# A change to a kernel

A Trainium2 kernel in raw Bass. Each change is traced through the code before it is run; then its result is given, and at the end why.

## The inputs

From the reference program:

~~~python
D_MODEL = 1024
BATCH = 1
SEQ = 1024
DEPTH = 2
DEC_BATCH = 8
DEC_SEQ = 1
PAST_LEN = 1024
PAGE_SIZE = 128
N_A_LAYERS = DEPTH // 2
N_B_LAYERS = DEPTH - N_A_LAYERS
D_RNN = D_MODEL
LRU_HEADS = 8
LRU_BLOCK = D_RNN // LRU_HEADS
LRU_CONV_W = 4
LRU_C = 8.0
N_HEADS = 16
HEAD_DIM = 64
N_KV_HEADS = 4
GROUP = N_HEADS // N_KV_HEADS
Q_WIDTH = N_HEADS * HEAD_DIM
L_CMP = 32
D_CMP = 16
CMP_HIDDEN = 128
L_SEL = 64
TOP_N = 8
WINDOW = 512
Q_BLOCK = 128
ROT_DIM = HEAD_DIM // 4
ROPE_THETA = 500000.0
N_KV_SLOTS = 4
D_FF = 3 * D_MODEL
FFN_CONV_W = 3
N_MOD = 6
EPS = 1e-6
NEG_INF = -1e30
FORCED_SCORE = 1e6
kernel_name = 'hawk_nsa_yoco_decode_step'
~~~

The reference program's inputs, by name, type and shape:

~~~text
x_prompt: float32 [1, 1024, 1024]
x_sample: float32 [8, 1, 1024]
c_prompt: float32 [1, 1024]
c_sample: float32 [8, 1024]
cache_nsa_kv: float32 [80, 128, 4, 4, 64]
page_table: int32 [8, 8]
state_nsa_win: float32 [8, 512, 2, 4, 64]
state_lru_h: float32 [1, 8, 1024]
state_lru_conv: float32 [1, 8, 3, 1024]
state_ffn_conv: float32 [2, 8, 2, 6144]
w_mod: float32 [2, 1024, 6144]
b_mod: float32 [2, 6144]
g_norm: float32 [2, 4, 1024]
w_lru_in: float32 [1, 1024, 2048]
b_lru_in: float32 [1, 2048]
w_lru_conv: float32 [1, 4, 1024]
b_lru_conv: float32 [1, 1024]
w_lru_gate: float32 [1, 2, 8, 128, 128]
b_lru_gate: float32 [1, 2, 1024]
lru_lambda: float32 [1, 1024]
w_lru_out: float32 [1, 1024, 1024]
g_kv: float32 [1024]
w_mod_kv: float32 [1024, 2048]
b_mod_kv: float32 [2048]
w_kv: float32 [1024, 1536]
pe_cmp: float32 [2, 32, 64]
w_cmp1: float32 [2, 2048, 128]
b_cmp1: float32 [2, 128]
w_cmp2: float32 [2, 128, 64]
w_nsa_qg: float32 [1, 1024, 1072]
w_nsa_out: float32 [1, 1024, 1024]
w_ffn_in: float32 [2, 1024, 6144]
w_ffn_conv: float32 [2, 3, 6144]
b_ffn_conv: float32 [2, 6144]
w_ffn_out: float32 [2, 3072, 1024]
~~~

## The kernel

This version passes the check below. Parts that the changes do not touch are left out, as marked.

~~~python
import numpy as np
import concourse.bass as bass
from concourse import mybir
F32 = mybir.dt.float32
F32R = mybir.dt.float32r
I32 = mybir.dt.int32
ALU = mybir.AluOpType
ACT = mybir.ActivationFunctionType
AXX = mybir.AxisListType.X
ds = bass.ds
P = 128
D = 1024
KT = D // P
# ... lines 14 to 16 left out
NCH = 3
CH = TOK // NCH
NC = 1 + NS
# ... lines 20 to 23 left out
PAIRS = 4
# ... lines 25 to 64 left out
def build(nc, a, o):
    base = 16512
    at = [base]
    def sb(name, shape, dt=F32, offset=None):
        size = 4 * int(np.prod(shape[1:]))
        if offset is None:
            offset = at[0]
            at[0] += (size + 31) // 32 * 32
        return nc.alloc_sbuf_tensor_at(name, shape, dt, offset=offset).ap()
# ... lines 74 to 78 left out
    w_raw = [sb(f"w_raw{i}", [P, 1024]) for i in range(2)]
    w_hi = [sb(f"w_hi{i}", [P, 1024], F32R) for i in range(2)]
    w_lo = [sb(f"w_lo{i}", [P, 1024], F32R) for i in range(2)]
    modT = sb("modT", [P, 112, NC])
    vec = sb("vec", [P, NV])
    spots = {"ident": at[0]}
    ident = sb("ident", [P, P])
    spots["rms"] = at[0]
    rms = sb("rms", [P, TOK])
    spots["cos"] = at[0]
    cosT = sb("cosT", [P, TOK])
    sinT = sb("sinT", [P, TOK])
    ts = sb("ts", [P, KT, NS])
    misc = sb("misc", [P, 8])
    deps, zero, one = misc[:, 0:1], misc[:, 1:2], misc[:, 2:3]
    ones = one.broadcast_to([P, P])
    mark, dmark, pmark = misc[0:1, 3:4], misc[0:1, 4:5], misc[0:1, 5:6]
    k_new = sb("k_new", [P, 2, 2, NS])
    spots["v_new"] = at[0]
    v_new = sb("v_new", [NS, 2, 256])
# ... lines 99 to 105 stand in the diff
    rst = sb("rst", [P, KT + 1], offset=spots["v_new"] + 1664)
    assert at[0] <= 229368, at[0]
    def view(name, region, shape, dt=F32, at_byte=0):
        assert at_byte + 4 * int(np.prod(shape[1:])) <= REG * 5
        return sb(name, shape, dt, offset=reg[region] + at_byte)
# ... lines 111 to 121 left out
    OS = [view("o_lo", 2, [P, KT, TOK], F32R), view("o_hi", 3, [P, KT, TOK], F32R)]
# ... lines 123 to 127 left out
    G = [view("g_hi", 1, [P, PAIRS, TOK], F32R), view("g_lo", 1, [P, PAIRS, TOK], F32R, REG // 2)]
# ... lines 129 to 142 left out
    def kvbuf(name, shape, dt, off):
        return view(name, 0, shape, dt, off)
    K2 = [kvbuf("k2_k", [P, 8, 4, 64], F32, 0), kvbuf("k2_v", [P, 8, 4, 64], F32, 8192)]
    KH = [kvbuf("k_sel", [P, 2, NPR], F32, 16384), kvbuf("k_win", [P, 2, NPR], F32, 24576)]
    VT = [kvbuf("v_sel", [P, QT, 256], F32, 49152), kvbuf("v_win", [P, QT, 256], F32, 57344)]
    kb = [kvbuf(f"kb{i}", [P, WIDE], F32, 33024 + 4192 * i) for i in range(2)]
    kx = kvbuf("kx", [P, WIDE], F32, 33024 + 2 * 4192)
    perm = kvbuf("perm", [P, P], F32, 65536)
    aw = [wbase]
    def awbuf(name, shape, dt=F32):
        ap = sb(name, shape, dt, offset=aw[0])
# ... lines 154 to 156 left out
    selm = awbuf("selm", [P, 4, QT, 16])
    gtok = awbuf("gtok", [P, QT, 48])
    gsmp = awbuf("gsmp", [NS, 48])
    wmask = awbuf("wmask", [P, 640])
# ... lines 161 to 167 stand in the diff
    RING = 32
    ring = [kvbuf(f"ring{h}", [P, RING * P], F32, 32768 * h) for h in range(2)]
    pbuf = [kvbuf(f"pbuf{i}", [P, NPR], F32, 4096 * i) for i in range(2)]
    C = pack([("w1k", [P, 16, P], F32), ("w1v", [P, 16, P], F32), ("w2", [P, 2, 64], F32), ("pe", [P, 64], F32),
# ... lines 172 to 174 left out
              ("cm", [P, 8], F32), ("cs", [P, 8], F32), ("ct", [P, 4, P], F32)], 3)
    C["b1c"] = misc[:, 6:8]
    OC = view("oc", 2, [P, KT, TOK])
# ... lines 178 to 205 left out
    sw1v = sb("sw1v", [P, 16, P], offset=aw0 + 16384)
    qpad = [qp0, qp1]
    shid = sb("shid", [P, 2, 4, 64], offset=aw0)
    s_w = sb("s_w", [P, 513], offset=aw0 + 3776 + 2 * 8192)
    PA = nc.alloc_psum_tensor("PA", [P, NCH, 512], F32).ap()
    PB = nc.alloc_psum_tensor("PB", [P, NCH, 512], F32).ap()
    both = nc.alloc_psum_tensor("PCD", [P, 2, 512], F32).ap()
    PC, PD = both[:, 0, :], both[:, 1, :]
    PS = [PA, PB]
    S = {}
    def sem(n):
        if n not in S:
            S[n] = nc.alloc_semaphore(n)
        return S[n]
# ... lines 220 to 224 left out
        return modT[:, PLACE[slot] * KT + c, 0:1]
    def mrows(slot):
        return modT[:, PLACE[slot] * KT:(PLACE[slot] + 1) * KT, :]
    def msamp(slot):
# ... lines 229 to 244 stand in the diff
        rows_of(pe, n * 16 + 16, PC)
        if p == 0 and isinstance(c, int) and c == 0:
            return
# ... lines 248 to 265 stand in the diff
        g = 64 if slot == 13 else (4 * (slot // 6) + {1: 0, 2: 1, 4: 2, 5: 3}[slot % 6]) * KT
        dve.scalar_tensor_tensor(m, m, 0.0 if slot % 6 in (2, 5) else 1.0, vb("g_norm", g, KT, NC), ALU.add, ALU.mult)
        dve.drain()
    def mod_load(sp, p, tiles=mt):
        after(sp, sem("md_rows"), p)
        t = p * 2 + FIRST
        src = a["mw"][t:t + 2] if isinstance(p, int) else a["mw"][ds(t, 2)]
        sp.dma_start(tiles, src.rearrange("t p n -> p t n")).then_inc(sem("mt_in"), 16)
# ... lines 274 to 280 left out
    def v(name, c):
        if isinstance(c, int):
            return vec[:, VC[name] + c:VC[name] + c + 1]
        return vec[:, ds(c + VC[name], 1)]
    def vb(name, c, n, inner):
        return vec[:, VC[name] + c:VC[name] + c + n].unsqueeze(2).broadcast_to([P, n, inner])
# ... lines 287 to 296 left out
    def square(act, n, k, src):
# ... lines 298 to 300 left out
        act.activation(c3(out) if src.ndim == 3 else out, src, ACT.Square).then_inc(sem("nsq_ready"), 1)
# ... lines 302 to 309 left out
    def stats(pe, n, evicted):
        warm(pe, PC, {1: 12, 3: 26, 5: 12, 7: 16}[n])
        pe.wait_ge(*evicted)
# ... lines 313 to 319 left out
        if n < 7:
            after(pe, sem("md_add"), 9 if n == 1 else 0)
# ... lines 322 to 335 left out
    def ffn_act(act, l):
        E0, D0, t0 = FFN_EV[l], FFN_DONE[l], (T_FFN0, T_FFN1)[l]
        act.wait_ge(sem("x_spill"), (64, 192)[l])
        def pair(c, p, mod):
            n = c * PAIRS + (p + FT * l)
            for b, u in enumerate(("ua", "ub")):
                if p == 0:
                    act.wait_ge(sem("tile_done"), c * 16 + (D0 + b + 1) - 8 * (0 if isinstance(c, int) and c == 0 else 1))
# ... lines 344 to 348 left out
                act.activation(c3(F[u][:, 2:2 + WIDE]), PS[(D0 + b) % 2][:, :, 0:CW], ACT.Copy).then_inc(sem("ev_act"), 1)
# ... lines 350 to 353 left out
        def first_sums():
            for n in range(KT):
                act.wait_ge(sem("tile_done"), D0 + 10 + n + 1)
                act.activation(c3(O0[:, n, :]), PS[(D0 + n) % 2][:, :, 0:CH], ACT.Copy).then_inc(sem("sum_out"), 1)
# ... lines 358 to 366 left out
    def ffn_dve(dve, l):
# ... lines 368 to 387 left out
        def conv(c, p, n, f):
            for b, (u, z) in enumerate(((F["ua"], F["za"]), (F["ub"], F["zb"]))):
# ... lines 390 to 393 left out
                if last:
# ... lines 395 to 399 left out
                    dve.tensor_tensor(u[:, 2 + 2 * CW:2 + TOK], ps[:, 2, 0:TOK - 2 * CW], rms[:, 2 * CW:TOK],
                                      ALU.mult).then_inc(sem("ev_act"), 1)
                    dve.drain()
                else:
                    dve.wait_ge(sem("ev_act"), (c * 8 + (FFN_EV[l] + 2 * p + b + 1)))
# ... lines 405 to 430 left out
        def last_gated(p, n, f):
            dve.wait_ge(sem("gelu_ready"), n + 1)
            for i in range(NCH):
                cs = slice(i * CH, (i + 1) * CH)
# ... lines 435 to 444 left out
                dve.tensor_tensor(G[1][:, p, cs], F["g32"][:, cs], G[0][:, p, cs].bitcast(F32),
                                  ALU.subtract).then_inc(sem("g_third" if i < NCH - 1 else "g_ready"), 1)
        def sums_out(c, first):
            for n in range(KT):
                dve.wait_ge(sem("tile_done"), c * 16 + (D0 + 10 + n + 1 if not (first == "last") else D0 + 8 + n + 1))
                ps = PS[(D0 + n) % 2][:, :, 0:CH]
                dst = c3(O0[:, n, :])
                dve.tensor_tensor(dst, dst, ps, ALU.add).then_inc(sem("sum_out"), 1)
# ... lines 453 to 456 left out
        def chunk(c):
            for p in range(PAIRS):
                n = c * PAIRS + (p + FT * l)
                f = c * PAIRS + p
                conv(c, p, n, f)
                if p == 0 and not (isinstance(c, int) and c < 2):
                    sums_out(c - 1, False)
                elif p == 0 and c == 1:
                    dve.wait_ge(sem("tile_done"), D0 + 10 + KT)
                if isinstance(c, int) and c == CHUNKS - 1 and p == PAIRS - 1:
                    last_gated(p, n, f)
# ... lines 468 to 474 stand in the diff
            chunk(c)
        chunk(CHUNKS - 1)
        if l == 0:
            prepare(dve, 5)
# ... lines 479 to 482 left out
    def ffn_pe(pe, tile, norm_tiles, l):
        t0 = (T_FFN0, T_FFN1)[l]
        E0, V0, D0 = FFN_EV[l], 48 * l, FFN_DONE[l]
        def products(ws, ps, acts, k, w0, first, last):
            whi, wlo = w_hi[ws], w_lo[ws]
            for n, (w, x) in enumerate(((whi, acts[0]), (whi, acts[1]), (wlo, acts[0]))):
                for c in range(NCH):
                    mm = pe.matmul(PS[ps][:, c, 0:CH], w[:, w0:w0 + P], x[:, k, c * CH:(c + 1) * CH],
                                   start=(first and n == 0), stop=(last and n == 2))
            return mm
        def up(c, p, w, ws=None):
            for b in range(2):
                pe.wait_ge(sem("w_split"), w + b + 1)
                if p == 1 and not (isinstance(c, int) and c == 0):
                    pe.wait_ge(sem("sum_out"), c * 8 + (V0 + b - 1))
                else:
                    pe.wait_ge(sem("ev_act"), c * 8 + (E0 + 2 * p + b - 1))
                tile(None, ws if ws and b == 0 else (t0 + b) % 2, (D0 + b) % 2, HB, width=CW)
        def down(c, w, last_chunk=False):
            if last_chunk:
                pe.wait_ge(sem("w_split"), w + 1)
                pe.wait_ge(sem("g_ready"), c * PAIRS + (3 + FT * l))
                for b in range(2):
                    pe.wait_ge(sem("ev_act"), c * 8 + (E0 + b + 7))
# ... lines 507 to 510 left out
                for i in range(NCH):
                    if i < NCH - 1:
                        pe.wait_ge(sem("g_third"), 2 * l + i + 1)
                    else:
                        pe.wait_ge(sem("g_ready"), c * PAIRS + (4 + FT * l))
# ... lines 516 to 521 left out
            else:
                pe.wait_ge(sem("g_ready"), c * PAIRS + (PAIRS + FT * l))
            for d in range(1 if last_chunk else 0, 4):
                pe.wait_ge(sem("w_split"), w + d + 1)
                for b in range(2):
                    if d == 0:
                        pe.wait_ge(sem("ev_act"), c * 8 + (E0 + b + 9))
                    else:
                        pe.wait_ge(sem("sum_out"), c * 8 + (V0 + 2 * d + b - 1))
                    tile(None, (t0 + d) % 2, (D0 + b) % 2, G, K=PAIRS, kw=256, off=b * P)
        for p in range(PAIRS):
# ... lines 533 to 540 left out
        def chunk(c, mod):
# ... lines 542 to 546 left out
            for p in range(1, PAIRS):
                up(c, p, w + 4 + 2 * p)
                if mod:
                    ffn_mod(pe, c, p)
# ... lines 551 to 557 stand in the diff
    VAL = (6, 7, 10, 11)
    KV_EV, KV_DONE = 72, 120
    def aux_uses():
        use, at_use = {}, 0
# ... lines 562 to 567 left out
    PCD = [PC, PD]
    def kv_act(act):
# ... lines 570 to 575 left out
        for n in range(12):
# ... lines 577 to 584 left out
            act.activation(c3(kb[n % 2]), PS[n % 2][:, :, 0:CW], ACT.Copy).then_inc(sem("ev_act"), 1)
# ... lines 586 to 595 left out
    def kv_pe(pe, tile, norm_tiles, first_tiles):
# ... lines 597 to 613 left out
        for n in range(2, 12):
            pe.wait_ge(sem("w_split"), T_KV + n + 1)
            pe.wait_ge(sem("ev_act"), KV_EV + n - 1)
# ... lines 617 to 625 left out
    def kv_dve(dve):
        dve.tensor_copy(csil2, csil)
        dve.tensor_copy(fold2, fold).then_inc(sem("csil_kept"), 1)
        dve.drain()
        dve.wait_ge(sem("rms_out"), 2)
        def scaled(n):
            k = kb[n % 2]
            dve.wait_ge(sem("ev_act"), KV_EV + n + 1)
# ... lines 634 to 638 left out
        def used(n):
            kind, t = n // 2, n % 2
            if kind < 2:
                for half in range(2):
                    for par in range(2):
                        src = kb[n % 2][half * 64:half * 64 + 64, 0:NPR].rearrange("p (n m two) -> p m n two", m=8, two=2)
                        cp = dve.tensor_copy(K2[kind][par * 64:par * 64 + 64, :, 2 * t + half, :], src[:, :, :, par])
                cp.then_inc(sem("kb_used"), 1)
            elif n in ROT:
# ... lines 648 to 651 left out
                for c in range(3):
                    u = USE[n] + c
                    dve.wait_ge(sem("aux_done"), u + 1)
                    cs = slice(c * CH, (c + 1) * CH)
                    dve.tensor_tensor(kx[:, cs], PCD[u % 2][:, 0:CH], sinT[:, cs], ALU.mult).then_inc(sem("aux_used"), 1)
# ... lines 657 to 662 left out
            else:
# ... lines 664 to 671 left out
                dve.tensor_copy(v_new[0:NS, b, t * P:(t + 1) * P], PCD[u % 2][0:NS, 0:P]).then_inc(sem("aux_used"), 1)
# ... lines 673 to 724 left out
    def norm_act(act, n, x_done, scale):
# ... lines 726 to 735 left out
        act.activation(rms[:, NPR:TOK], PD[:, 0:NS], ACT.Sqrt, bias=deps).then_inc(sem("sqrt_done"), 1)
        act.wait_ge(sem("rms_spread2"), n // 2)
        act.activation(rms[:, 0:512], PC, ACT.Copy)
        act.activation(rms[:, 512:1024], PD, ACT.Copy).then_inc(sem("rms_out"), 1)
    Q_EV, Q_DONE = 84, 132
    def q_pe(pe, tile):
        for n in range(2, 9):
            pe.wait_ge(sem("w_split"), T_Q + n + 1)
            pe.wait_ge(sem("ev_act"), Q_EV + n - 1)
            tile(None, n % 2, n % 2, HB, width=CW, freed="q_free" if n == 8 else None)
    def gates_pe(pe):
# ... lines 747 to 749 left out
        pe.transpose(PD[0:NS, 0:48], rms[0:48, NPR:TOK], ident[0:48, 0:48]).then_inc(sem("gt_done"), 1)
    def q_rows(n):
        return XQ[:, n * TOK:n * TOK + WIDE] if n < 8 else kx
    def q_act(act):
        act.wait_ge(sem("x_spill"), 128)
        for n in range(9):
            act.wait_ge(sem("tile_done"), Q_DONE + n + 1)
            after(act, sem("q_scaled"), n)
            act.activation(c3(q_rows(n)), PS[n % 2][:, :, 0:CW], ACT.Copy).then_inc(sem("ev_act"), 1)
# ... lines 759 to 763 left out
        act.activation(flat(C["ct"])[:, 0:2 * P], PC[:, 0:2 * P], ACT.Copy).then_inc(sem("cmp_hidden"), 1)
    def q_dve(dve):
        for n in range(9):
            q = q_rows(n)
            dve.wait_ge(sem("ev_act"), Q_EV + n + 1)
# ... lines 769 to 780 left out
        dve.tensor_tensor(C["b1c"], PD[:, 64:66], vec[:, VC["b_cmp1"]:VC["b_cmp1"] + 2], ALU.add).then_inc(sem("cmp_ready"), 1)
        dve.wait_ge(sem("gt_done"), 1)
        dve.tensor_scalar(flat(gtok), PC[:, 0:QT * 48], 0.5, 0.5, ALU.mult, ALU.add)
        dve.tensor_scalar(gsmp, PD[0:NS, 0:48], 0.5, 0.5, ALU.mult, ALU.add).then_inc(sem("gates_ready"), 1)
# ... lines 785 to 798 left out
    def stage_c_pe(pe):
# ... lines 800 to 807 left out
        pe.wait_ge(sem("ev_act"), Q_EV + 8)
        compress_pe(pe, 0, 0, 16).then_inc(sem("cmp_mm"), 1)
        pe.wait_ge(sem("cmp_hidden"), 1)
        for kv in range(2):
            mm = pe.matmul(PD[:, 64 + kv:65 + kv], flat(C["ct"])[:, kv * P:(kv + 1) * P], fold2[:, 0:1], start=True, stop=True,
                           skip_group_check=True)
# ... lines 814 to 817 left out
        pe.wait_ge(sem("ev_act"), Q_EV + 9)
# ... lines 819 to 838 left out
        for half in range(2):
            for t in range(2):
                mm = pe.matmul(PB[64 * half:64 * half + 63, 2, t * 64:(t + 1) * 64], C["hid"][:, 1, 2 * t + half, 0:63],
                               C["w2"][:, 1, :], start=True, stop=True, skip_group_check=True)
        mm.then_inc(sem("cmp_mm"), 1)
        for u in range(16):
# ... lines 845 to 853 left out
            for r in range(4):
                mm = pe.transpose(PB[:, u % 2, r * P:(r + 1) * P], pbuf[u % 2][:, 512 + r * P:512 + (r + 1) * P], ident)
            mm.then_inc(sem("ctr_done"), 1)
            pe.wait_ge(sem("md_ev"), 32 + u)
            rows_of(pe, 16 * (u // 2 + 1), PA[:, 2, :], csil2, mt2[u % 2], f"mt2_in{u % 2}")
# ... lines 859 to 871 stand in the diff
        act.wait_ge(sem("cmp_ready"), 1)
        act.activation(C["hid"][:, 0, :, 0:63], hidden(PB[:, 0, :]), ACT.Gelu_apprx_tanh,
                       bias=C["b1c"][:, 0:1]).then_inc(sem("cmp_hidden"), 1)
        act.wait_ge(sem("cmp_mm"), 5)
        act.activation(C["hid"][:, 1, :, 0:63], hidden(PB[:, 1, :]), ACT.Gelu_apprx_tanh,
                       bias=C["b1c"][:, 1:2]).then_inc(sem("cmp_hidden"), 1)
# ... lines 878 to 883 left out
        for u in range(16):
# ... lines 885 to 889 left out
            act.activation(flat(C["ct"]), PB[:, u % 2, :], ACT.Copy).then_inc(sem("ct_ready"), 1)
            row_out(act, 32 + u, PA[:, 2, :], mr2)
            act.wait_ge(sem("oc_mm"), u + 1)
            act.activation(OC[:, t * 4:t * 4 + 4, i * P:(i + 1) * P], PCD[u % 2].rearrange("p (r n) -> p r n", n=P),
                           ACT.Copy).then_inc(sem("oc_done"), 1)
# ... lines 895 to 900 left out
    def select_blocks(dve, im, out, top, im2, n, rows=P):
# ... lines 902 to 927 left out
    def stage_c_dve(dve):
# ... lines 929 to 960 left out
        for u in range(16):
# ... lines 962 to 971 left out
            dve.tensor_reduce(C["cs"], s3, AXX, ALU.add)
# ... lines 973 to 976 left out
                dve.tensor_scalar(C["cs"], C["cs"], 1e-30, None, ALU.max)
# ... lines 978 to 982 left out
            dve.tensor_tensor(s3, s3, bn(C["cs"], i), ALU.mult).then_inc(sem("pc_done"), 1)
# ... lines 984 to 986 left out
            if u == 0:
                dve.wait_ge(sem("cmp_mm"), 6)
                for half in range(2):
                    vs = slice(64 * half, 64 * half + 63)
                    cp = dve.tensor_copy(C["vc"][vs, :, 64 * half:64 * half + 64],
                                         PB[vs, 2, 0:128].rearrange("p (t n) -> p t n", n=64))
# ... lines 993 to 1009 left out
                rotate_dve(dve, u - 1, 1)
            if u in (3, 7, 11):
                rank_four(dve, t, i - 3)
# ... lines 1013 to 1022 stand in the diff
        if step == 0:
            dve.wait_ge(sem("qpk_in"), 16 * (4 + 2 * t))
            dve.tensor_tensor(qpk, qpk, cosT, ALU.mult)
# ... lines 1026 to 1039 left out
    def tables_in(sp):
        sp.wait_ge(sem("kb_rotated"), 4)
        for dst, src in ((cosT, a["cos_packed"]), (sinT, a["sin_packed"])):
            sp.dma_start(dst, src).then_inc(sem("qpk_in"), 16)
    def pack_in(sp, t):
# ... lines 1045 to 1051 left out
        for i, dst in enumerate((qpk, qsw)):
            sp.dma_start(dst, q_dram[i][t * P:(t + 1) * P]).then_inc(sem("qpk_in"), 16)
# ... lines 1054 to 1068 left out
    GROUPS, LAST_GROUP, FIRST_GROUP, UNIT_END, SLOT, EVICTED = [], [], [], [], [], []
# ... lines 1070 to 1091 left out
    def runs(g, split_diagonal):
        j, tiles = GROUPS[g]
# ... lines 1094 to 1101 left out
    def att_pe(pe):
# ... lines 1103 to 1105 left out
        pe.wait_ge(sem("md_add"), 18)
# ... lines 1107 to 1118 left out
        def transposes(g):
            j, tiles = GROUPS[g]
            pe.wait_ge(sem("p_ready"), 2 * (2 * j + tiles[-1][0]) + 2)
# ... lines 1122 to 1129 left out
        def values(g):
            j, tiles = GROUPS[g]
# ... lines 1132 to 1153 left out
    def att_act(act):
        def copy_out(g):
# ... lines 1156 to 1158 left out
            act.activation(to, of, ACT.Copy).then_inc(sem("pt_ready"), 1)
# ... lines 1160 to 1173 left out
    def att_dve(dve):
        def maxima(g):
            j, tiles = GROUPS[g]
# ... lines 1177 to 1195 left out
        def add(j):
            r, t, i = BLOCKS[j]
            dve.wait_ge(sem("pv_done"), LAST_GROUP[j] + 1)
            dst = OC[:, r + 4 * t, i * P:(i + 1) * P]
            dve.tensor_tensor(dst, dst, PS[j % 2][:, 2, 0:P], ALU.add).then_inc(sem("oc_added"), 1)
# ... lines 1201 to 1216 left out
    def stage_c_pool(pool):
        for u in range(16):
# ... lines 1219 to 1226 left out
            pool.tensor_tensor(blocks(pb[:, 512:1024], i), blocks(pb[:, 0:512], i),
                               gtok[:, i, t * 8:t * 8 + 8].unsqueeze(2).broadcast_to([P, 8, seen(i)]), ALU.mult).then_inc(sem("pg_ready"), 1)
# ... lines 1229 to 1244 left out
    def new_rows(pe, s, b, out, rhs_of):
        q = s // 2
        for t in range(2):
            mm = pe.matmul(out, qpad[b][:, s, t, :], rhs_of(t), start=(s % 2 == 0 and t == 0), stop=(s % 2 == 1 and t == 1),
                           skip_group_check=True)
# ... lines 1250 to 1252 left out
    def smp_pe(pe):
        pe.wait_ge(sem("oc_added"), 64)
        pe.wait_ge(sem("smp_in"), 16 * 7)
        def rows(bank, c0, n, s):
# ... lines 1257 to 1264 left out
        for s in range(NS + 1):
            if s < NS:
# ... lines 1267 to 1271 left out
                for kv in range(2):
                    for m in range(16):
                        rhs = big[:, :, kv * 256 + (m % 8) * 32:kv * 256 + (m % 8) * 32 + 32].rearrange("p j (g b) -> p j g b", b=8)
                        dst = out[kv][:, :, 1:65] if m < 8 else out[kv][:, :, 0:64]
# ... lines 1276 to 1280 left out
            if s >= 1:
# ... lines 1282 to 1287 left out
                for g in range(4):
                    mm = pe.matmul(PD[0:63, g * 64:(g + 1) * 64], shid[:, 1, g, 0:63], sw2[:, 1, :], start=True, stop=True,
                                   skip_group_check=True)
# ... lines 1291 to 1303 left out
        pe.matmul(PD[:, 256:304], sE, gsmp, start=True, stop=True, skip_group_check=True).then_inc(sem("sgate_mm"), 1)
        pe.wait_ge(sem("pc_ready"), 1)
        pe.matmul(PA[:, 2, 256:320], perm, s_c, start=True, stop=True, skip_group_check=True).then_inc(sem("simp_mm"), 1)
# ... lines 1307 to 1309 left out
        pe.transpose(PB[0:NS, 1, P:2 * P], pnew[:, 1, :], ident).then_inc(sem("sT_done"), 1)
        pe.wait_ge(sem("sp_ready"), 2)
        pe.transpose(PD[0:64, 0:P], s_c, ident).then_inc(sem("sT_done"), 1)
# ... lines 1313 to 1327 left out
        pe.transpose(PB[0:NS, 1, 0:P], pnew[:, 0, :], ident).then_inc(sem("sT_done"), 1)
# ... lines 1329 to 1336 left out
        value_rows(0, lambda cs: pnT[:, 0, cs], lambda s: v_new[0:NS, 0, :], False, True).then_inc(sem("so_mm"), 1)
    def out_first(pe):
# ... lines 1339 to 1345 left out
        pe.wait_ge(sem("ev_act"), 92)
# ... lines 1347 to 1359 left out
    def smp_act(act):
        def keys_out(q):
            act.wait_ge(sem("page_used"), 2 * q + 2)
            for c in range(2):
                p = 32 * turned(q, c)
                act.activation(s_s[32 * q:32 * q + 32, c * 512:(c + 1) * 512], PA[p:p + 32, c, :], ACT.Copy).then_inc(sem("keys_out"), 1)
        for s in range(NS):
# ... lines 1367 to 1369 left out
            for kv in range(2):
                gl = act.activation(shid[:, kv, :, 0:63], hidden(PB[:, 1 + kv, :]), ACT.Gelu_apprx_tanh,
                                    bias=C["b1c"][:, kv:kv + 1])
# ... lines 1373 to 1376 left out
        for n, (buf, w) in enumerate(((s_c, 63), (s_w, 513), (s_s, 1025))):
            if n == 2:
                act.wait_ge(sem("sT_done"), 1)
                act.activation(pT[:, 8:12, :].rearrange("p k n -> p (k n)"), PC, ACT.Copy)
                act.activation(pnT[:, 1, :], PB[0:NS, 1, P:2 * P], ACT.Copy).then_inc(sem("pT_early"), 1)
                act.wait_ge(sem("sT_done"), 2)
                act.activation(pT[0:64, 12, :], PD[0:64, 0:P], ACT.Copy).then_inc(sem("pT_early"), 1)
# ... lines 1384 to 1387 left out
        act.activation(pT[:, 0:4, :].rearrange("p k n -> p (k n)"), PA[:, 0, :], ACT.Copy).then_inc(sem("pT_half"), 1)
        act.wait_ge(sem("vwin_used"), 1)
        for k in range(KT):
            act.activation(OS[1][:, k, 0:NPR], OC[:, k, 0:NPR], ACT.Copy).then_inc(sem("o_hi"), 1)
        act.wait_ge(sem("so_copied"), 1)
        act.activation(OS[1][:, :, NPR:TOK], OC[:, :, NPR:TOK], ACT.Copy).then_inc(sem("o_hi"), 1)
    def smp_dve(dve):
# ... lines 1395 to 1407 left out
        for s in range(NS):
            dve.wait_ge(sem("skc_done"), s + 1)
            dve.tensor_copy(kcs, PC[:, 0:126].rearrange("p (t n) -> p t n", n=63))
            dve.tensor_copy(vcs[0:63, s, :], PD[0:63, 0:256]).then_inc(sem("skc_ready"), 1)
# ... lines 1412 to 1469 left out
        def low(k, cols):
            src = OC[:, :, cols] if k is None else OC[:, k, cols]
            hi = OS[1][:, :, cols] if k is None else OS[1][:, k, cols]
            dst = OS[0][:, :, cols] if k is None else OS[0][:, k, cols]
            dve.tensor_tensor(dst, src, hi.bitcast(F32), ALU.subtract).then_inc(sem("o_ready"), 1)
# ... lines 1475 to 1478 left out
        dve.tensor_copy(s_w[:, 0:512].rearrange("p (a n) -> p a n", n=256), PB[:, 0:3:2, 0:256]).then_inc(sem("so_rows"), 1)
# ... lines 1480 to 1484 left out
        for t in range(2):
            for half in range(2):
                hs = slice(64 * half, 64 * half + 64)
                for par in range(2):
                    x0 = 48 * par + 8 * t + 4 * half
                    dst = OC[hs, 4 * t:4 * t + 4, NPR + par:TOK:2].rearrange("p r (a s) -> p a s r", a=2)
# ... lines 1491 to 1496 left out
    def smp_sp(sp):
# ... lines 1498 to 1502 left out
        for dst, n in ((sw1k, "w1k"), (sw1v, "w1v"), (sw2, "w2"), (perm, "rowsum"), (sE, "rows"), (s_hm, "head_of_row"), (s_smp, "sample_of_row")):
            sp.dma_start(flat(dst), a[n]).then_inc(sem("smp_in"), 16)
        sp.wait_ge(sem("ptab_in"), 16)
        def pages(s, src, dst, name, first=0, last=PAGES):
            for j in range(first, last):
                page = sp.value_load(ptab[0:1, s * PAGES + j:s * PAGES + j + 1], min_val=0, max_val=NPHYS - 1)
                sp.dma_start(dst(j), a[src][ds(page, 1)].rearrange("o p n -> (o p) n")).then_inc(sem(name), 16)
# ... lines 1510 to 1530 left out
    def _(sp):
        for dst, src in ((cT, a["cT"]), (vec, a["vec"]), (fold, a["fold"]), (ident, a["ident"])):
            sp.dma_start(dst, src).then_inc(sem("const_in"), 16)
# ... lines 1534 to 1538 left out
        def tile_load(t, b):
            after(sp, sem("w_split"), t - 1)
            src = a["w"][t] if isinstance(t, int) else a["w"][ds(t, 1)].rearrange("o p n -> (o p) n")
            sp.dma_start(w_raw[b], src).then_inc(sem(f"w_in{b}"), 16)
# ... lines 1543 to 1555 left out
        def gate_weights(j):
            after(sp, sem("gate_mm"), j * 3)
            src = a["gw"][j] if isinstance(j, int) else a["gw"][ds(j, 1)].rearrange("o p n -> (o p) n")
            sp.dma_start(L["gw"], src).then_inc(sem("gw_in"), 16)
# ... lines 1560 to 1614 left out
        sp.wait_ge(sem("md_fold"), 32)
        for dst, src in ((cosT, a["cos"]), (sinT, a["sin"])):
            sp.dma_start(dst, src).then_inc(sem("rope_in"), 16)
# ... lines 1618 to 1633 left out
        for dst, n in ((C["cadd"], "cadd"), (C["cmul"], "cmul"), (C["m1"], "m1"), (C["m2"], "m2"), (wmask, "wmask")):
            sp.dma_start(flat(dst), a[n]).then_inc(sem("att_in"), 16)
# ... lines 1636 to 1704 left out
    def _(act):
# ... lines 1706 to 1709 left out
        def squares(n, src, ready):
            b = NB[NREG[n]]
            for k in range(KT):
# ... lines 1713 to 1716 left out
                act.activation(b[f"sq{k % 2}_{NREG[n]}"], src[:, k, :], ACT.Square).then_inc(sem("sq_ready"), 1)
            act.wait_ge(sem("sq_used"), 4 * n + 8)
            act.activation(c3(rms), PA[:, :, 0:CH], ACT.Sqrt, bias=deps).then_inc(sem("sqrt_done"), 1)
        def root(n):
            act.wait_ge(sem("col_sums"), n // 2 + 1)
            act.activation(rst, PA[:, 0, 0:KT + 1], ACT.Sqrt, bias=deps).then_inc(sem("sqrt_done"), 1)
            if n < 7:
                for half in range(2):
                    act.wait_ge(sem("rms_spread"), n + half)
                    act.activation(rms[:, half * 512:half * 512 + 512], PCD[half], ACT.Copy).then_inc(sem("row_out"), 1)
# ... lines 1727 to 1737 left out
        for b in range(4):
            act.wait_ge(sem("mod_mm"), b + 1)
            act.activation(mrow[:, b, :], PB[:, b, :] if b < 3 else PC, ACT.Copy).then_inc(sem("mod_row"), 1)
        act.wait_ge(sem("prep_done"), 1)
        modulate(0, HA, 1, 0)
        def lru_gates(j):
            act.activation(mark, deps[0:1, :], ACT.Tanh)
            row_out(act, j, PD)
            for c in range(NCH):
# ... lines 1747 to 1750 left out
                cs = slice(c * CH, (c + 1) * CH)
# ... lines 1752 to 1761 left out
            act.activation(L["lq"], L["lq"], ACT.Identity, bias=lhalf, scale=0.5).then_inc(sem("t3_ready"), 1)
# ... lines 1763 to 1765 left out
        def lru_tail():
            j = KT - 1
            row_out(act, j, PD)
            for c in range(NCH):
# ... lines 1770 to 1772 left out
                cs = slice(c * CH, (c + 1) * CH)
# ... lines 1774 to 1782 left out
                act.activation(L["lq"][:, cs], L["lq"][:, cs], ACT.Identity, bias=lhalf, scale=0.5).then_inc(sem("t3_ready"), 1)
            act.wait_ge(sem("root_used"), j)
            for c in range(NCH):
                cs = slice(c * CH, (c + 1) * CH)
                act.activation(rms[:, cs], L["tr"][:, cs], ACT.Sqrt).then_inc(sem("root_ready"), 1)
        def lru_y(j):
# ... lines 1789 to 1791 left out
            act.activation(c3(kslice(Y, j)), PA[:, :, 0:CH], ACT.Gelu_apprx_tanh, bias=v("b_lru_in", j)).then_inc(sem("ev_act"), 1)
        def lru_u(j):
# ... lines 1794 to 1796 left out
            act.activation(c3(L["lu"][:, 3:3 + TOK]), PB[:, :, 0:CH], ACT.Identity,
                           bias=v("b_lru_in", j + 8)).then_inc(sem("ev_act"), 1)
# ... lines 1799 to 1816 left out
        act.activation(WX[1][0], w_raw[0], ACT.Copy).then_inc(sem("wx_hi"), 1)
        row_out(act, 8, PC)
        for n in range(KT):
            act.wait_ge(sem("tile_done"), 16 + n + 1)
            square(act, 1, n, PS[n % 2][:, :, 0:CH])
            act.activation(c3(O1[:, n, :]), PS[n % 2][:, :, 0:CH], ACT.Copy).then_inc(sem("ev_act"), 1)
# ... lines 1823 to 1839 left out
        for n in range(KT):
            act.wait_ge(sem("tile_done"), 141 + n + 1)
            square(act, 5, n, PS[n % 2][:, :, 0:CH])
            act.activation(c3(O1[:, n, :]), PS[n % 2][:, :, 0:CH], ACT.Copy).then_inc(sem("ev_act"), 1)
# ... lines 1844 to 1851 left out
    def _(pe):
# ... lines 1853 to 1877 left out
        for b in range(4):
            pe.wait_ge(sem(f"mw_in{b}"), 16)
            bank = PB[:, b, :] if b < 3 else PC
# ... lines 1881 to 1891 left out
        def norm_tiles(t, p0, hn, evicted, n):
            r = NREG[n]
            root = NB[r][f"t0_{r}"]
            for b in range(2):
                pe.wait_ge(sem("w_split"), t + b + 1)
                after(pe, sem("ev_act"), evicted + b)
# ... lines 1898 to 1920 left out
            pe.matmul(PD[:, 0:NS], ones, rms[:, NPR:TOK], start=True, stop=True).then_inc(sem("part_sums"), 1)
# ... lines 1922 to 1934 left out
        def first_tiles(t, p0, hn, evicted, between):
# ... lines 1936 to 1943 left out
            after(pe, sem("ev_act"), evicted)
# ... lines 1945 to 1951 left out
            after(pe, sem("ev_act"), evicted + 1)
# ... lines 1953 to 1958 left out
                    if b == 0:
                        pe.wait_ge(sem("h_ready"), 8 * hn + k + 1)
                    mm = terms(b, k, ((w_hi, HB[1]),), range(NCH), False, k == KT - 1)
                mm.then_inc(sem("tile_done"), 1)
# ... lines 1963 to 1977 stand in the diff
                pe.wait_ge(sem("md_ev"), j + 1)
            pe.matmul(PD[:, 0:CH], L["gw"][:, P:2 * P], x, start=True, stop=True).then_inc(sem("gate_mm"), 1)
        def lru_pair(j):
# ... lines 1981 to 1988 stand in the diff
        lru_pair(0)
        lru_pair(1)
# ... lines 1991 to 1996 stand in the diff
                    mm = pe.matmul(PS[n][:, c, 0:CH], w[:, k * P:(k + 1) * P], x[:, k, c * CH:(c + 1) * CH],
                                   start=(k == 0 and i == 0), stop=(k == KT - 1 and i == 2))
            return mm
        pe.wait_ge(sem("w_split"), T_LRUO + 1)
        pe.wait_ge(sem("ev_act"), 2 * KT)
# ... lines 2002 to 2007 left out
        pe.wait_ge(sem("md_add"), 7)
        for c in range(NCH):
            x = L["uc"][:, c * CH:(c + 1) * CH]
            pe.matmul(GB[c][0], L["gw"][:, 0:P], x, start=True, stop=True)
            if c == 0:
                pe.wait_ge(sem("md_ev"), KT)
            if c == 2:
                pe.wait_ge(sem("gate_ev"), 3 * KT - 2)
            pe.matmul(GB[c][1], L["gw"][:, P:2 * P], x, start=True, stop=True).then_inc(sem("gate_mm"), 1)
# ... lines 2017 to 2023 stand in the diff
        rows_of(pe, 16 * 9, PC)
        for c in range(NCH):
            pe.wait_ge(sem("s_ready"), KT + c)
# ... lines 2027 to 2030 left out
        def out_rest(pe):
            for n in range(1, KT):
                pe.wait_ge(sem("w_split"), T_O + n + 1)
                pe.wait_ge(sem("ev_act"), 93 + n - 1)
                tile(None, (T_O + n) % 2, n % 2, [OS[1], OS[0]])
        for n in range(2, KT):
            pe.wait_ge(sem("w_split"), T_LRUO + n + 1)
            pe.wait_ge(sem("ev_act"), 16 + n - 1)
            tile(None, WX[1] if n == 2 else n % 2, n % 2, SS)
            if n == 2:
                pe.wait_ge(sem("md_add"), 8)
            if n < 5:
# ... lines 2043 to 2049 stand in the diff
        kv_pe(pe, tile, norm_tiles, first_tiles)
        q_pe(pe, tile)
        stage_c_pe(pe)
        att_pe(pe)
# ... lines 2054 to 2056 left out
        stats(pe, 5, (sem("ev_act"), 101))
# ... lines 2058 to 2060 left out
    def _(dve):
# ... lines 2062 to 2100 left out
        def normed_samples(src, r=rms[:, NPR:TOK]):
            dve.tensor_tensor(ts, src[:, :, NPR:TOK], r.unsqueeze(1).broadcast_to([P, KT, NS]), ALU.mult)
            dve.drain()
        def modulate(n, src, dst, scale, shift):
# ... lines 2105 to 2119 left out
            for k in range(KT + 1):
# ... lines 2121 to 2125 left out
                if k >= 1:
                    dve.wait_ge(sem("hi_done"), k)
                    dve.tensor_tensor(dst[1][:, k - 1, 0:NPR], b[f"h{(k - 1) % 2}_{NREG[n]}"][:, 0:NPR],
                                      dst[0][:, k - 1, 0:NPR].bitcast(F32), ALU.subtract).then_inc(sem("h_ready"), 1)
            dve.drain()
        def residual(r, n, src, gate, scale=None, shift=None):
# ... lines 2132 to 2139 left out
            rows = rms[:, 0:NPR] if n < 7 else flat(PB[:, 0:2, :])
# ... lines 2141 to 2198 left out
        def lru_decay(j):
            tr, ti, q, am, uc = (L[n] for n in ("tr", "ti", "lq", "am", "uc"))
            dve.wait_ge(sem("gate_ev"), j * 3 + 3)
            dve.scalar_tensor_tensor(ti, ti, 1.0, uc, ALU.add, ALU.mult).then_inc(sem("u_used"), 1)
            dve.wait_ge(sem("t3_ready"), j + 1)
            dve.scalar_tensor_tensor(am, tr, 1.0, q, ALU.add, ALU.mult)
            dve.drain()
            dve.scalar_tensor_tensor(q, am, 2.0, q, ALU.subtract, ALU.mult)
            dve.drain()
            dve.scalar_tensor_tensor(am, tr, 1.0, q, ALU.subtract, ALU.mult)
            dve.scalar_tensor_tensor(q, ti, -1.0, q, ALU.mult, ALU.mult).then_inc(sem("ti_used"), 1)
            dve.drain()
# ... lines 2211 to 2227 left out
        def lru_tail():
            j = KT - 1
            tr, ti, q, am, uc, hs = (L[n] for n in ("tr", "ti", "lq", "am", "uc", "hs"))
            for c in range(NCH):
                cs = slice(c * CH, (c + 1) * CH)
# ... lines 2233 to 2242 left out
            for c in range(NCH):
                cs = slice(c * CH, (c + 1) * CH)
                ps = slice(c * CH, min((c + 1) * CH, NPR))
                dve.wait_ge(sem("root_ready"), j + c + 1)
                dve.tensor_tensor(q[:, cs], q[:, cs], rms[:, cs], ALU.mult)
# ... lines 2248 to 2250 left out
                dve.tensor_tensor_scan(hs[:, ps], am[:, ps], q[:, ps], hs[:, c * CH - 1:c * CH] if c else 0.0, ALU.mult, ALU.add)
# ... lines 2252 to 2257 left out
                dve.tensor_tensor(y[:, cs], hs[:, cs], y[:, cs], ALU.mult)
                dve.drain()
                dve.tensor_copy(SS[0][:, j, cs], y[:, cs])
                dve.drain()
                dve.tensor_tensor(SS[1][:, j, cs], y[:, cs], SS[0][:, j, cs].bitcast(F32),
                                  ALU.subtract).then_inc(sem("s_ready"), 1)
            dve.wait_ge(sem("w_split"), T_LRUO + 2)
# ... lines 2265 to 2291 stand in the diff
        residual(0, 1, O1, 2, 4, 3)
        lo_rows(dve, 1, 2, 4)
        ffn_dve(dve, 0)
        residual(1, 3, O0, 5, 13, 12)
# ... lines 2296 to 2312 left out
def _ffn_tiles(w_in, w_out):
# ... lines 2314 to 2318 left out
    tiles = []
# ... lines 2320 to 2364 left out
def _layout(I):
# ... lines 2366 to 2383 left out
    tiles = []
# ... lines 2385 to 2449 left out
~~~

## The check

Each version is built for the chip and then run in the instruction-level simulator with its race detector on. The run must end, and the outputs must be finite and agree with the reference within bounds. A version can fail by a data race, a semaphore race, a deadlock, NaN or inf, wrong values, a read of memory that it has not written, or a refusal by the build. The simulator fills memory that was never written with NaN and refuses most reads of bytes that still belong to an earlier tile. The race detector takes semaphore waits and drains, with what follows from them, as order. Queue order serves between TensorE's matmuls and transposes, except in the row-tile case below; on another engine it does not order a compute instruction's write after an earlier compute instruction's read, whatever the distance. It also counts as data races, when nothing orders them, two engines on one PSUM bank and 32-partition quadrant, reads included; two matmuls from different row tiles of one tiling mode into one bank and quadrant; and two Pool instructions in which different Q7 cores both read or both write the same 16 partitions, the cores being counted from each operand's start partition. A wait on an engine's compute instruction covers its earlier compute instructions. Most reads of SBUF or PSUM bytes last written under another tensor's name are refused, padding included.

## Change 1, to the kernel above

~~~diff
--- before.py
+++ after.py
@@ -99,7 +99,7 @@
     csil = sb("csil", [P, 96], offset=spots["v_new"])
     fold = sb("fold", [P, NC], offset=spots["v_new"] + 384)
     mt = sb("mt", [P, 2, TOK], offset=spots["cos"])[:, :, 0:NPR]
-    mr = sb("mr", [P, 2, P], offset=spots["v_new"] + 512)
+    mr = sb("mr", [P, P], offset=spots["v_new"] + 512)
     sp2 = sb("sp2", [P, KT], offset=spots["v_new"] + 1536)
     sp2n = sb("sp2n", [P, KT], offset=spots["v_new"] + 1568)
     lhalf = sb("lhalf", [P, 1], offset=spots["v_new"] + 1600)
@@ -161,7 +161,7 @@
     pt = [awbuf(f"pt{i}", [P, 2, 512]) for i in range(2)]
     mt2 = [view("mt2_even", 3, [P, 2, NPR]), view("mt2_odd", 3, [P, 2, NPR], F32, 8192)]
     qpk, qsw = kvbuf("qpk", [P, TOK], F32, 33024), kvbuf("qsw", [P, TOK], F32, 33024 + 4192)
-    mr2 = kvbuf("mr2", [P, 2, P], F32, 41376)
+    mr2 = kvbuf("mr2", [P, P], F32, 41376)
     csil2, fold2 = kvbuf("csil2", [P, 96], F32, 46016), kvbuf("fold2", [P, NC], F32, 46400)
     nmx, psm = awbuf("nmx", [P, 16, 2]), awbuf("psm", [P, 16, 2])
     q_keep = view("q_keep", 3, [P, 4, NS], F32, 33024)
@@ -229,16 +229,16 @@
         return modT[:, PLACE[slot] * KT:(PLACE[slot] + 1) * KT, 1:NC]
     def rows_of(pe, landed, bank, cs=csil, tiles=mt, loaded="mt_in"):
         pe.wait_ge(sem(loaded), landed)
-        for k in range(KT):
-            q = 32 * (k % 4)
-            mm = pe.matmul(bank[q:q + 32, 0:2 * P].rearrange("p (e n) -> p e n", n=P), cs[:, NC * k:NC * k + 32],
-                           tiles[:, :, k * P:(k + 1) * P], start=(k < 4), stop=(k >= 4), skip_group_check=True)
+        for k in range(KT // 2):
+            for e in range(2):
+                for h in range(2):
+                    q, kk = 64 * e + 32 * h, 4 * h + k
+                    mm = pe.matmul(bank[q:q + 32, 0:P], cs[:, NC * kk:NC * kk + 32], tiles[:, e, kk * P:(kk + 1) * P],
+                                   start=(k == 0), stop=(k == KT // 2 - 1), skip_group_check=True)
         mm.then_inc(sem("md_rows"), 1)
-    def fold_of(pe, evicted, out, rows=mr, f=fold):
+    def fold_of(pe, evicted, out, rows=mr):
         pe.wait_ge(sem("md_ev"), evicted)
-        for e in range(2):
-            mm = pe.matmul(out[:, e * NC:(e + 1) * NC], rows[:, e, :], f, start=True, stop=True, skip_group_check=True)
-        mm.then_inc(sem("md_fold"), 1)
+        pe.transpose(out, rows, ident).then_inc(sem("md_fold"), 1)
     def ffn_mod(pe, c, p):
         n = c * PAIRS + (p + 12)
         pe.wait_ge(sem("md_ev"), n)
@@ -248,18 +248,20 @@
         if p == 1:
             pe.wait_ge(sem("md_add"), c + 9)
         q = (p - 1) % PAIRS
-        fold_of(pe, n, PD[:, 2 * q * NC:2 * (q + 1) * NC])
+        fold_of(pe, n, PD[:, q * P:(q + 1) * P])
     def row_out(act, p, bank, rows=mr):
         act.wait_ge(sem("md_rows"), p + 1)
         after(act, sem("md_fold"), p)
-        act.activation(rows, bank[:, 0:2 * P].rearrange("p (e n) -> p e n", n=P), ACT.Copy).then_inc(sem("md_ev"), 1)
+        act.activation(rows, bank[:, 0:P], ACT.Copy).then_inc(sem("md_ev"), 1)
     def add_bias(dve, d0, n, src, folded):
         t = d0 + FIRST
         dst = modT[:, t:t + n, :] if isinstance(d0, int) else modT[:, ds(t, n), :]
         bias = vec[:, t:t + n] if isinstance(d0, int) else vec[:, ds(t, n)]
+        part = src.rearrange("p (t h c) -> p t h c", h=2, c=32)
         dve.wait_ge(sem("md_fold"), folded)
-        dve.tensor_tensor(dst, src.rearrange("p (q c) -> p q c", c=NC), bias.unsqueeze(2).broadcast_to([P, n, NC]),
-                          ALU.add).then_inc(sem("md_add"), 1)
+        dve.tensor_tensor(dst, part[:, :, 0, 0:NC], bias.unsqueeze(2).broadcast_to([P, n, NC]), ALU.add)
+        dve.drain()
+        dve.tensor_tensor(dst, dst, part[:, :, 1, 0:NC], ALU.add).then_inc(sem("md_add"), 1)
     def prepare(dve, slot):
         dve.drain()
         m = modT[:, PLACE[slot] * KT:(PLACE[slot] + 1) * KT, :]
@@ -468,7 +470,7 @@
                 else:
                     gated(c, p, n)
                 if p == 0 and l == 0 and not (isinstance(c, int) and c == 0):
-                    add_bias(dve, c * 8 + 16, 8, PD[:, 0:8 * NC], c * PAIRS + 12)
+                    add_bias(dve, c * 8 + 16, 8, PD, c * PAIRS + 12)
         chunk(0)
         chunk(1)
         with dve.Fori(2, CHUNKS - 1) as c:
@@ -551,7 +553,7 @@
         for c in range(1, CHUNKS - 1):
             chunk(c, l == 0)
         if l == 0:
-            fold_of(pe, 32, PD[:, 6 * NC:8 * NC])
+            fold_of(pe, 32, PD[:, 3 * P:4 * P])
         chunk(CHUNKS - 1, False)
         down(CHUNKS - 1, t0 + 68, True)
     ROT = (4, 5, 8, 9)
@@ -859,13 +861,13 @@
             if u >= 1:
                 if u % 4 == 1:
                     pe.wait_ge(sem("md_add"), 14 + u // 4)
-                n = 2 * ((u - 1) % 4) * NC
-                fold_of(pe, 32 + u, PB[:, 2, n:n + 2 * NC], mr2, fold2)
+                n = (u - 1) % 4 * P
+                fold_of(pe, 32 + u, PB[:, 2, n:n + P], mr2)
             pe.wait_ge(sem("ct_ready"), u + 1)
             if u == 0:
                 pe.wait_ge(sem("cmp_ready"), 3)
             pe.matmul(PCD[u % 2], C["vc"][:, t, :], flat(C["ct"]), start=True, stop=True).then_inc(sem("oc_mm"), 1)
-        fold_of(pe, 48, PB[:, 2, 6 * NC:8 * NC], mr2, fold2)
+        fold_of(pe, 48, PB[:, 2, 3 * P:4 * P], mr2)
     def stage_c_act(act):
         act.activation(mark, deps[0:1, :], ACT.Gelu_apprx_tanh)
         act.wait_ge(sem("cmp_mm"), 2)
@@ -1013,10 +1015,10 @@
             if u % 4 < 2 and u >= 4:
                 drop_four(dve, (u - 4) // QT, (u - 4) % QT // 4 * 4, u % 4)
             if u >= 4 and u % 4 == 0:
-                add_bias(dve, 56 + 2 * u, 8, PB[:, 2, 0:8 * NC], 32 + u)
+                add_bias(dve, 56 + 2 * u, 8, PB[:, 2, :], 32 + u)
                 if u != 8:
                     prepare(dve, 7 + u // 4)
-        add_bias(dve, 88, 8, PB[:, 2, 0:8 * NC], 48)
+        add_bias(dve, 88, 8, PB[:, 2, :], 48)
         prepare(dve, 11)
         dve.drain()
     def rotate_dve(dve, step, t):
@@ -1963,15 +1965,14 @@
         def lru_mod(j):
             after(pe, sem("gate_ev"), j * 3)
             rows_of(pe, j * 16 + 16, PD)
-            if not isinstance(j, int) or j > 0:
-                pe.wait_ge(sem("ev_act"), j * 2 + 2)
-                fold_of(pe, j, PB[:, 2, CH:CH + 2 * NC])
         def gate_chunk(j, c):
             if c == 0:
                 lru_mod(j)
             pe.wait_ge(sem("uc_ready"), j + 1)
             pe.wait_ge(sem("gw_in"), (j + 1) * 16)
             after(pe, sem("gate_ev"), j * 3 + c)
+            if c == 0 and not (isinstance(j, int) and j == 0):
+                fold_of(pe, j, PC[:, CH:CH + P])
             x = L["uc"][:, c * CH:(c + 1) * CH]
             pe.matmul(PC[:, 0:CH], L["gw"][:, 0:P], x, start=True, stop=True)
             if c == 0:
@@ -1981,8 +1982,6 @@
             for b in range(2):
                 pe.wait_ge(sem("w_split"), j * 2 + b + 1)
                 after(pe, sem("ev_act"), j * 2 + b - 1)
-                if b and (not isinstance(j, int) or j > 1):
-                    pe.wait_ge(sem("md_add"), j - 1)
                 first = isinstance(j, int) and j == 0
                 tile(None, b, b, HA, h0=0 if first and b == 0 else None,
                      between=None if first or b else lambda c: gate_chunk(j - 1, c))
@@ -1991,6 +1990,8 @@
         with pe.Fori(2, KT) as j:
             lru_pair(j)
         lru_mod(KT - 1)
+        pe.wait_ge(sem("ev_act"), 2 * KT)
+        fold_of(pe, KT - 1, PB[:, 2, CH:CH + P])
         def out_terms(n, k, thirds=range(NCH)):
             for i, (w, x) in enumerate(((w_hi[n], SS[0]), (w_hi[n], SS[1]), (w_lo[n], SS[0]))):
                 for c in thirds:
@@ -2017,7 +2018,7 @@
         pe.wait_ge(sem("s_ready"), 7)
         out_terms(0, 6)
         pe.wait_ge(sem("gate_ev"), 3 * KT)
-        fold_of(pe, 8, PD[:, P:P + 2 * NC])
+        fold_of(pe, 8, PD[:, P:2 * P])
         pe.wait_ge(sem("w_split"), T_LRUO + 2)
         for k in range(7):
             out_terms(1, k)
@@ -2043,7 +2044,7 @@
                 pe.wait_ge(sem("md_ev"), 8 + n - 1)
                 rows_of(pe, 16 * (9 + n - 1), PC)
             if n < 6:
-                fold_of(pe, 8 + n - 1, PD[:, 2 * (n - 2) * NC:2 * (n - 1) * NC])
+                fold_of(pe, 8 + n - 1, PD[:, (n - 2) * P:(n - 1) * P])
         stats(pe, 1, (sem("ev_act"), 24))
         ffn_pe(pe, tile, norm_tiles, 0)
         stats(pe, 3, (sem("sum_out"), CHUNKS * 8))
@@ -2265,27 +2266,27 @@
             dve.wait_ge(sem("wx_hi"), 1)
             dve.tensor_tensor(WX[1][1], w_raw[0], WX[1][0].bitcast(F32), ALU.subtract).then_inc(sem("w_split"), 1)
             dve.drain()
-        pair = PB[:, 2, CH:CH + 2 * NC]
+        pair = PC[:, CH:CH + P]
         lru_conv(0)
         lru_decay(0)
         lru_conv(1)
         lru_state(0)
         with dve.Fori(2, KT - 1) as j:
+            lru_decay(j - 1)
             add_bias(dve, j * 2 - 4, 2, pair, j - 1)
-            lru_decay(j - 1)
             lru_conv(j)
             lru_state(j - 1)
+        lru_decay(KT - 2)
         add_bias(dve, 10, 2, pair, 6)
-        lru_decay(KT - 2)
         lru_state(KT - 2)
-        add_bias(dve, 12, 2, pair, 7)
+        add_bias(dve, 12, 2, PB[:, 2, CH:CH + P], 7)
         lru_conv(KT - 1)
         lru_tail()
-        add_bias(dve, 14, 2, PD[:, P:P + 2 * NC], 8)
+        add_bias(dve, 14, 2, PD[:, P:2 * P], 8)
         prepare(dve, 2)
         for k in range(1, 6):
             acc_add(dve, 1, k)
-        add_bias(dve, 16, 8, PD[:, 0:8 * NC], 12)
+        add_bias(dve, 16, 8, PD, 12)
         prepare(dve, 4)
         for k in range(6, KT):
             acc_add(dve, 1, k)
~~~

### Trace

1. Hunks, in order.
- `mr` and `mr2` shrink from [P,2,P] to [P,P].
- `rows_of` now issues 16 matmuls of N=128, with the output quadrant chosen by (e,h). `fold_of` becomes one transpose against `ident`.
- `ffn_mod` folds into PD at `q*P`, and `row_out` copies 128 columns.
- `add_bias` becomes two adds with a drain between them and one `md_add` increment.
- The FFN caller passes the whole PD, and the last FFN fold goes to PD[384:512].
- Stage C folds into PB bank 2 at `(u-1)%4*P`, and its readers take the whole bank.
- In the LRU the fold moves from `lru_mod` (PB bank 2) to `gate_chunk` c==0 (PC columns CH:CH+P). The `ev_act` wait leaves `lru_mod` and the `md_add` wait leaves `lru_pair`. Fold 7 stays in PB behind its own `ev_act` wait.
- Fold 8 and folds 9 to 12 take 128 columns each. On DVE, `add_bias` moves after `lru_decay`.

2. Sizes. With NS=8, NC=9, NPR=1024 and TOK=1032, CH=344. CH+P=472, which is inside 512. The stationary slice for kk=7 is columns 63:95 of a 96-wide `csil`. The new `mr` occupies v_new+512 to +1024, below `sp2` at 1536. `mr2` ends at 41888, inside its old footprint.

3. Arithmetic of `rows_of`. For e=0,h=0 the quadrant is 0 and kk=0,1,2,3; for e=1,h=1 it is 96 and kk=4..7. Every (e,kk) pair is met once: 4·2·2=16. `start=(k == 0)` fires once per quadrant and `k==3` stops it. The Trainium skill's PSUM page gives the zero region as bank × written quadrants, so a start in one quadrant does not clear another. All four quadrants are written before `row_out` reads 128 partitions. Contraction is K=128, so no different row tiles share the bank; the quadrants are column tiles. The last matmul carries `md_rows`, and matmuls complete in order.

4. Meaning of the transpose. Output column 64e+32h+c holds the partial for tile e, half h and sample c. `"p (t h c) -> p t h c"` with h=2, c=32 gives t=2 for 128 columns and t=8 for 512. Adding h=0, bias and h=1 over c 0:NC gives the full sum. Rows c=9..31 are finite products with neighbouring `csil` columns and are never read by `add_bias`. The fold used to cancel such rows with the zero rows of `fold`; now the slice skips them.

5. `add_bias` operands. The first add takes PSUM plus `vec`; the second takes SBUF `dst` plus PSUM. Each has one PSUM input. The second reads what the first wrote, and `dve.drain()` stands between. `md_add` is on the second only, so every count is unchanged.

6. Is `ident` present at the first fold? It is loaded with `fold` in the same `const_in` batch at the start of the SP program, and later code transposes with it (`gates_pe`, stage C, `smp_pe`). The exact PE wait is in left-out lines. `fold` needed an order from the same counter. `fold2[:, 0:1]` is still read and still written by `kv_dve`.

7. LRU fold into PC, PE side. `gate_chunk(0,0)` has no fold. For j=1: `lru_mod(1)` waits `gate_ev` 3 and writes rows to PD; then `uc_ready` 2, `gw_in` and `gate_ev` 3; then `fold_of(1)` waits `md_ev` 1 and writes PC[344:472]; then the gate matmul writes PC[0:344] with start. Clearing written-bits there harms nothing, since the transpose is finished and nothing accumulates on it. Folds 1 to 6 arise at j=1..6 inside pairs 2..7.

8. Can DVE read PC while ACT or PE touches it? Trip j=2: `lru_decay(1)` waits `gate_ev` 6, so all three evictions of step 1 are over. Then `add_bias(0,2,pair,1)` reads PC. The next PC write is `gate_chunk(2,0)`, behind `uc_ready` 3, which `lru_conv(2)` gives after the add in DVE order; a wait covers earlier instructions. A middle trip j=4 has the same shape: `gate_ev` 12, fold 3, then `uc_ready` 5. Last: `lru_decay(6)` waits `gate_ev` 21, then the add of fold 6. The following gates write `GB`, whose definition is left out, behind `pe.wait_ge(sem("md_add"), 7)`. The move of `lru_decay` ahead of the add is exactly what makes the PC read safe.

9. Deadlock in that loop? ACT `row_out(j)` needs `md_rows` j+1 and `md_fold` j. Both now come before the first gate matmul of step j, and the PD matmul waits `md_ev` j+1 afterwards. Fold j needs `md_ev` j, from the previous step. Fold j now also needs `uc_ready` j+1, but so did the gate matmul that ACT consumes in the same function. `lru_conv(j)` depends on `lru_decay(j-1)` and the u eviction, not on `row_out(j)`, as far as the printed lines show. The ACT loop order is left out.

10. Removed waits. `ev_act` 2j+2 protected PB bank 2, which is no longer folded into in the loop; PD rows still wait `gate_ev` 3j. `md_add` j-1 protected PB against DVE reads, now absent there. Fold 7 has `pe.wait_ge(sem("ev_act"), 2 * KT)` before it, and its reader ends at `md_add` 7, before the tail gates. `mr` is overwritten only after `md_fold` p.

11. PD reuse. Fold 8 goes to PD[128:256] and is read as `md_add` 8; PE waits 8 at n==2 before fold 9. Folds 9..12 fill 0:512 and `add_bias(16, ...)` is `md_add` 9, awaited by `stats` n=1. In FFN 0, n=13,14,15,16 land at q=0,1,2,3; c=1 adds at fold 16 giving `md_add` 10, and p==1 waits c+9=10. The last is fold 32 at 3P, read by chunk 5 if CHUNKS is 6, which D_FF/128/4 gives.

12. Stage C. u=1..4 write columns 0,128,256,384; DVE adds at u=4 after fold 36, `md_add` 15; PE u=5 waits 14+1=15. Fold 48 takes 3P and yields `md_add` 18, which `att_pe` awaits. The u==0 `vc` copy out of the same bank should precede fold 33 through `cmp_ready` 3, whose increment is left out; the old fold also overlapped those columns.

13. Forecast. No fault is met in the printed lines. The riskiest new access is DVE's read of PC beside the gates, closed by `gate_ev` in `lru_decay` before it and `uc_ready` after it. The remaining doubt is unseen code around `ident` and the whole-bank use of PD and PB bank 2. The version should pass.

Verdict before the run: it passes the check (chance of passing: 84 in 100).

### Result

The version passed the check. It also gave the right result on a Trainium2 chip.

## Why change 1 passed

A near version failed with a data race:

~~~text
PsumBankConflict: PSUM bank conflict (core 0): DVE READ(PCD) and the earlier Activation READ(PCD) both use PSUM bank 6, partitions 0-31, and nothing orders them: the earlier instruction is Activation instruction #63 and engine DVE is only synchronized with Activation instructions through #56.
Prior Instruction I-4187 : ACT Activation out=[dt.float32@tr_130_set+344:[[1032, 128], [1, 344]]] in=[dt.float32@PCD_set:[[1024, 128], [1, 344]], dt.float32@vec_56_set:R[Activation_tmp_4173][[650, 128], [1, 1]], 0.5, 0] func=ActivationFunctionType.Tanh 
[cut]
~~~

From that version to this one:

~~~diff
--- before.py
+++ after.py
@@ -2273,10 +2273,10 @@
         lru_state(0)
         with dve.Fori(2, KT - 1) as j:
+            lru_decay(j - 1)
             add_bias(dve, j * 2 - 4, 2, pair, j - 1)
-            lru_decay(j - 1)
             lru_conv(j)
             lru_state(j - 1)
+        lru_decay(KT - 2)
         add_bias(dve, 10, 2, pair, 6)
-        lru_decay(KT - 2)
         lru_state(KT - 2)
         add_bias(dve, 12, 2, PB[:, 2, CH:CH + P], 7)
~~~

The riskiest place is DVE's read of `pair = PC[:, CH:CH + P]`. PC is the first bank of `PCD`, and each step's first gate product lands in PC[:, 0:CH], from which Activation reads it. Waiting on `md_fold` orders the add only after the transpose on the TensorEngine, which is issued before that step's gate matmul; it says nothing about Activation's later read of the same bank.

In this version `lru_decay(j - 1)` comes first, and its `dve.wait_ge(sem("gate_ev"), j * 3 + 3)`, with j−1 for j, requires all three gate evictions of that step. The next write to PC waits for `uc_ready`, which on the likely reading `lru_conv(j)` raises after the add.

The near version had `add_bias` before `lru_decay`. Its message names the pair: a DVE read of `PCD` in bank 6, and an Activation Tanh reading 344 columns at the bank's start, with DVE synchronised only through Activation #56 while the reader is #63. The columns are disjoint, yet the rule counts bank and quadrant, reads included. The check states it, and the Trainium skill's PSUM page agrees: two reading engines collide on the chip. `lru_decay(KT - 2)` before `add_bias(10, ...)` closes the last trip likewise.

The trace in hindsight. The forecast was right. Step 8 decided it: it names the moved `lru_decay` and its `gate_ev` wait (6 for j=2, 12 for j=4, 21 for the last), and these recount correctly. Step 8 also rested on `lru_conv` raising `uc_ready`, and on `GB`, both in left-out lines; step 6 on the load order of `ident`; step 9 on Activation's loop order; step 11 on CHUNKS being 6; step 12 on the increments of `cmp_ready`. The pass settles these doubts for the simulator, and the chip run gave the right result.

To carry over. When a fold is moved into free columns of a PSUM bank that another engine evicts, check that its reader is ordered with that engine's evictions, because disjoint columns, and a wait on a writer that was issued before those evictions, do not prevent a bank conflict.
